# A change to a kernel

A Trainium2 kernel in raw Bass. Each change is traced through the code before it is run; then its result is given, and at the end why.

## The inputs

From the reference program:

~~~python
D_MODEL = 2048
BATCH = 1
SEQ = 256
DEPTH = 1
CHUNK = 64
Q_BLOCK = 128
MIX_WIDTH = D_MODEL
EPS = 1e-6
MLA_HEADS = 8
MLA_Q_LORA = 512
MLA_KV_LORA = 256
MLA_NOPE = 128
MLA_ROPE = 64
MLA_V = 128
ROPE_BASE = 10000.0
SB_HEADS = 8
SB_DIM = 64
FOX_HEADS = 8
FOX_DIM = 64
IN_SIZES = (MLA_Q_LORA, MLA_KV_LORA, MLA_ROPE, 3 * SB_HEADS * SB_DIM, 3 * FOX_HEADS * FOX_DIM, FOX_HEADS)
IN_WIDTH = MLA_Q_LORA + MLA_KV_LORA + MLA_ROPE + 3 * SB_HEADS * SB_DIM + 3 * FOX_HEADS * FOX_DIM + FOX_HEADS
OUT_SIZES = (MLA_HEADS * MLA_V, SB_HEADS * SB_DIM, FOX_HEADS * FOX_DIM)
D_FF = 4 * D_MODEL
kernel_name = 'hybrid_mla_stickbreak_fox_block'
_drawn_inputs = setup_inputs
def setup_inputs(seed: int = 0) -> dict:
    key = jax.random.key(seed)
    ks = jax.random.split(key, 20)
    n = jax.random.normal
    f32 = jnp.float32
    L, D = DEPTH, D_MODEL
    return {
        'x': n(ks[0], (BATCH, SEQ, D), f32),
        'c': n(ks[1], (BATCH, D), f32),
        'w_ada': n(ks[2], (L, D, 6 * D), f32) * (0.5 * D ** -0.5),
        'b_ada': n(ks[3], (L, 6 * D), f32) * 0.01,
        'norm_mix': 1.0 + 0.02 * n(ks[4], (L, D), f32),
        'w_in': n(ks[5], (L, D, IN_WIDTH), f32) * D ** -0.5,
        'q_norm': 1.0 + 0.02 * n(ks[6], (L, MLA_Q_LORA), f32),
        'w_uq': n(ks[7], (L, MLA_Q_LORA, MLA_HEADS * (MLA_NOPE + MLA_ROPE)), f32) * MLA_Q_LORA ** -0.5,
        'kv_norm': 1.0 + 0.02 * n(ks[8], (L, MLA_KV_LORA), f32),
        'w_ukv': n(ks[9], (L, MLA_KV_LORA, MLA_HEADS * (MLA_NOPE + MLA_V)), f32) * MLA_KV_LORA ** -0.5,
        'b_forget': 0.1 * n(ks[10], (L, FOX_HEADS), f32),
        'out_norm': 1.0 + 0.02 * n(ks[11], (L, MIX_WIDTH), f32),
        'w_out': n(ks[12], (L, MIX_WIDTH, D), f32) * MIX_WIDTH ** -0.5,
        'norm_ffn': 1.0 + 0.02 * n(ks[13], (L, D), f32),
        'w_ff1': n(ks[14], (L, D, D_FF), f32) * D ** -0.5,
        'w_ff2': n(ks[15], (L, D_FF, D), f32) * D_FF ** -0.5,
        'final_norm': 1.0 + 0.02 * n(ks[16], (D,), f32),
    }
def setup_inputs(seed=0):
    import zlib
    import numpy as np
    out = dict(_drawn_inputs(seed))
    spreads = {}
    factors = {'b_ada': 2.997,
     'norm_mix': 8.0,
     'q_norm': 8.0,
     'kv_norm': 8.0,
     'b_forget': 8.0,
     'out_norm': 21.845,
     'norm_ffn': 16.76,
     'final_norm': 24.563}
    for name, (base, spread) in spreads.items():
        noise = np.random.default_rng([zlib.crc32(name.encode()), seed]).standard_normal(out[name].shape)
        drawn = base * np.exp(spread * noise) if base else spread * noise
        out[name] = __import__('jax').numpy.asarray(drawn.astype(out[name].dtype))
    for name, factor in factors.items():
        out[name] = (out[name] * factor).astype(out[name].dtype)
    return out
~~~

## The kernel

This version passes the check below. Parts that the changes do not touch are left out, as marked.

~~~python
from contextlib import ExitStack
import numpy as np
import concourse.bass as bass
from concourse import mybir
P = 128
D, S, FF = 2048, 256, 8192
EPS = 1e-6
KT = D // P
H, QL, KVL, NOPE, ROPE, VD = 8, 512, 256, 128, 64, 128
DH = 64
CHUNK, ROPE_BASE = 64, 10000.0
MASKED = -1e30
BW = 512
UK = 2
UC = UK * BW
RING = 4
# ... lines 17 to 19 left out
U_UQ, U_UKV = 3 * (QL // P // UK), 4 * (KVL // P // UK)
U_LAT = U_UQ + U_UKV
LAT_ENDS = [1, 3, 5, 6, 7, 8, 9]
U_OUT = (D // BW) * (KT // UK)
HALF = FF // 2 // P
U_FF1 = (FF // 2 // BW) * (KT // UK)
U_FF2 = (D // BW) * (HALF // UK)
# ... lines 27 to 29 left out
UNITS = B_FF + 2 * (U_FF1 + U_FF2)
ADA = 4
SH_A, SC_A, G_A, SH_M, SC_M, G_M = range(6)
PARTS = (1, 1, 2, 2, 2)
PART_AT = (0, 1, 2, 4, 6, 8)
# ... lines 35 to 38 left out
def ada_of(a):
    if A_GA <= a < A_GM:
        m, half = (a - A_GA, 1) if a < A_X else (a - A_X, 0) if a < A_OUT else (a - A_X - 24, 1)
        return (G_A, SH_M, SC_M)[m // KT], m % KT, half
    pair, side, half = a // 4, a % 2, a % 4 // 2
    if a < A_GA:
        return (SC_A, SH_A)[side], pair, half
    return G_M, pair % 8 * 2 + side, half
# ... lines 47 to 53 left out
USE_FF1A, USE_FF2A, USE_FF1B, USE_FF2B, USE_END = 47, 55, 59, 67, 71
READY_XS, READY_ROT, READY_FFN, READY_END = 1, 2, 3, 4
R_MIX, R_CQ, R_CKV, R_O, R_FFN = 0, 8, 10, 11, 19
C_C, C_B, C_MIX, C_FFN, C_OUT, C_FIN, C_QN, C_KVN, C_BF, C_ONE, C_ID = np.cumsum(
    [0, D // P, 6 * KT, KT, KT, KT, KT, QL // P, KVL // P, 1, P]).tolist()
C_END = C_ID + P
K_ROT, K_COS, K_SIN, K_TRI, K_NEG, K_SEL, K_BF = np.cumsum([0, P, S, S, P, P, H]).tolist()
K_END = K_BF + 4 * P // 2
# ... lines 62 to 64 left out
AT_SB, AT_FX, AT_ML = 0, H, 2 * H
LAT_OF = ((0, 1), (2, 3), (4, 5), (6,), (7,), (8,), (9,))
# ... lines 67 to 80 left out
def hybrid_block(nc, xt_in, cols_in, consts_in, w_ada, weights, out):
    ctx = ExitStack()
    with ctx:
        def sb(name, shape, dt=F32, at=ctx):
            return at.enter_context(nc.sbuf_tensor(name, shape, dt))
        def sem(name):
            return ctx.enter_context(nc.semaphore(name))
        raw = sb("raw", [P, RING, UK, BW])
        w_hi = sb("w_hi", [P, RING, UK, BW], F32R)
        w_lo = sb("w_lo", [P, RING, UK, BW], F32R)
        xT = sb("xT", [P, KT, S])
        ada = sb("ada", [P, ADA, D // 2])
        c_rep = sb("c_rep", [P, D])
        tmp = sb("tmp", [P, 4, S])
        tmp2 = sb("tmp2", [P, 4, S])
        cols = sb("cols", [P, C_END])
        mod = sb("mod", [P, 6, KT])
        c_act = sb("c_act", [P, KT])
# ... lines 99 to 105 stand in the diff
        hss = sb("hss", [P, 2, HEADS])
        hy = sb("hy", [P, 2, HEADS])
        ht = sb("ht", [P, 2, HEADS])
        mx = sb("mx", [P, SOFT, 2])
        with ExitStack() as r:
            q_nope = sb("q_nope", [P, H, S], F32, r)
            k_nope = sb("k_nope", [P, H, S], F32, r)
            q_rope = sb("q_rope", [P, H // 2, S], F32, r)
            foxA = sb("foxA", [P, S], F32, r)
            foxG = sb("foxG", [P, S], F32, r)
# ... lines 116 to 122 stand in the diff
                qk = sb("qk", [P, 16, S], F32, v)
# ... lines 124 to 130 stand in the diff
            with ExitStack() as v:
                lat = sb("lat", [P, 6, 2, S], F32R, v)
            with ExitStack() as v:
                free = sb("free", [P, 3 * 1024], F32, v)
                pt = sb("pt", [P, 2, 3 * P], F32, v)
                el = sb("el", [P, 2, 3 * P], F32, v)
                sp = sb("sp", [P, 2, 3 * P], F32, v)
        act = sb("act", [P, HALF, 2, S], F32R)
        ssq = sb("ssq", [P, 4, S])
        sq = sb("sq", [P, 4, S])
        squares = (tmp, tmp2, sq, ssq)
        rope_raw = tmp
# ... lines 143 to 146 left out
        packed = consts[:, K_BF:K_END].bitcast(BF16)
# ... lines 148 to 150 left out
        probs = [scratch(tmp)[:, i * 384:i * 384 + 384] for i in range(2)]
        ps = [ctx.enter_context(nc.psum_tensor(f"ps{i}", [P, 4, 512], F32)) for i in range(2)]
        ld_cols, ld_const, ld_out = sem("ld_cols"), sem("ld_const"), sem("ld_out")
        ld_x = [sem(f"ld_x{i}") for i in range(4)]
        raw_full = [sem(f"raw_full{i}") for i in range(RING)]
        ada_full = [sem(f"ada_full{i}") for i in range(ADA)]
        hi_done = sem("hi_done")
        lo_pool, lo_vec = sem("lo_pool"), sem("lo_vec")
        unit_used = sem("unit_used")
        psum_ready = sem("psum_ready")
        psum_free = sem("psum_free")
# ... lines 162 to 165 left out
        t_done = sem("t_done")
        lat_summed = sem("lat_summed")
        one_added = sem("one_added")
        gain_ready = sem("gain_ready")
        zeroed = sem("zeroed")
        x_new = sem("x_new")
        sq_done = sem("sq_done")
        ssq_done = sem("ssq_done")
# ... lines 174 to 180 stand in the diff
        forget_step = sem("forget_step")
        neg_f_ready = sem("neg_f_ready")
        fox_filled = sem("fox_filled")
        fox_b_ready = sem("fox_b_ready")
        q_scaled = sem("q_scaled")
        kr_term, kr_turned, rope_turned, latent_read = sem("kr_term"), sem("kr_turned"), sem("rope_turned"), sem("latent_read")
        newton = sem("newton")
        ln_step = sem("ln_step")
# ... lines 189 to 200 left out
        def split(use):
            if USE_OUT <= use < USE_FFN:
                return (ps[0][:, 2:4, :], ps[1][:, 0:2, :])[(use - USE_OUT) % 2]
            return ps[use % 2][:, 0:2, :]
        def quarters(banks):
            return banks.rearrange("p b (h t) -> p (b h) t", h=2)
        def set_of(use):
            return quarters(split(use))
        latents = ps[0][:, 0:2, :]
        def in_use(p, b):
            return USE_IN + 8 * p + b + (1 if USE_IN + 8 * p + b >= USE_LST else 0)
        def lo_ready(u):
            return (lo_pool, u + 1) if u < B_FF else (lo_vec, u - B_FF + 1)
        crep_ps = [ps[h][:, 2:4, :].rearrange("p b n -> p (b n)") for h in range(2)]
# ... lines 215 to 221 left out
        def part_psum(b, use):
            return split(use) if b in V_BLOCKS else set_of(use)
        def ada_in_part(p, b):
            if p + 1 == len(PARTS):
                return range(A_GA + 3 * b, A_GA + 3 * b + 3)
            first, n = 8 * PART_AT[p + 1], 8 * PARTS[p + 1]
            over = 7 if PARTS[p] == 1 else 6
            return range(first + min(n, -(-n * b // over)), first + min(n, -(-n * (b + 1) // over)))
        def scaled(n):
            return n - 16 if n >= R_FFN else n - 8
        def z_bank(i):
            return ps[1][:, i % 3, :]
        def score_bank(j):
            return (ps[1][:, 0, :], ps[1][:, 1, :], ps[0][:, 0, :])[j % 3]
        def out_group(j):
            return j // 4 if j < H else 2 + (j - H) // 2
        def group_bank(g):
            return ps[1][:, 2 + g % 2, :]
        def soft_place(j):
            return AT_FX + j
        def late_bank(pair):
            return ps[0][:, 1, :] if pair < 4 else ps[0][:, pair % 2, :]
        @block.sync
        def _(sp):
            def load_unit(u):
                slot = u % RING
                if u >= RING:
                    sp.wait_ge(*lo_ready(u - RING))
                sp.dma_start(raw[:, slot, :, :].rearrange("p k n -> p (k n)"),
                             weights[u, :, :]).then_inc(raw_full[slot], 16)
            def load_ada(a):
                slot = a % ADA
                if a >= ADA:
                    sp.wait_ge(ada_done, a - ADA + 1)
                sp.dma_start(ada[:, slot, :], w_ada[a, :, :]).then_inc(ada_full[slot], 16)
            sp.dma_start(cols[:, :], cols_in).then_inc(ld_cols, 16)
            load_ada(0)
            for b in range(4):
                sp.dma_start(xT[:, 4 * b:4 * b + 4, :].rearrange("p k t -> p (k t)"),
                             xt_in[:, 4 * b * S:(4 * b + 4) * S]).then_inc(ld_x[b], 16)
            for a in range(1, ADA):
                load_ada(a)
            load_unit(0)
            for a in range(ADA, 8):
                load_ada(a)
            for u in range(1, RING):
                load_unit(u)
# ... lines 269 to 275 stand in the diff
                    for _ in range(n):
                        load_unit(u)
                        u += 1
            ahead = A_X
            for t in range(STEPS):
                while ahead < ada_at(t).stop + ADA:
                    load_ada(ahead)
                    ahead += 1
                for v in LAT_OF[t - 1] if 1 <= t < H else (-4, -3, -2, -1) if t == 0 else ():
# ... lines 285 to 294 left out
            for j in range(4):
                sp.wait_ge(result_ready, 4 * j + 4)
                src = (tmp, tmp2, sq, ssq)[j]
                sp.dma_start(out[:, 4 * j * S:(4 * j + 4) * S], scratch(src)).then_inc(ld_out, 16)
            sp.wait_ge(ld_out, 64)
        @block.scalar
        def _(sc):
            def hi(u0, step, it, j):
                slot = (u0 + j) % RING
                sc.wait_ge(raw_full[slot], 16 * ((u0 + j) // RING + 1) + (16 * step // RING) * it)
                if u0 + j >= RING:
                    sc.wait_ge(unit_used, u0 + j - RING + 1 + step * it)
                sc.activation(w_hi[:, slot, :, :], raw[:, slot, :, :], ACT.Copy).then_inc(hi_done, 1)
            def square(blocks, it, blk, added):
                sc.wait_ge(x_new, 4 * blocks + 8 * it)
                if added:
                    sc.wait_ge(ssq_done, added)
                sc.activation(sq[:, :, :], xT[:, blk:blk + 4, :], ACT.Square).then_inc(sq_done, 1)
            def square_tiles(blocks, added):
                sc.wait_ge(ssq_done, added)
                for n in range(4):
                    sc.wait_ge(x_new, 4 * blocks - 3 + n)
                    sc.activation(sq[:, n, :], xT[:, KT - 4 + n, :], ACT.Square).then_inc(sq_done, 1)
# ... lines 318 to 322 left out
            def mix_operand(j):
                sc.wait_ge(gain_ready, j + 1)
                sc.wait_ge(*((xn_first, 1) if j < 2 else (xn_rest, j // 2)))
                if j >= 2:
                    sc.wait_ge(op_lo, j - 1)
                else:
                    sc.wait_ge(psum_ready, READY_XS)
                for k in range(2):
                    ins = sc.activation(tmp[:, 2 * (j % 2) + k, :], xn[:, 2 * j + k, :], ACT.Identity,
                                        bias=mod[:, SH_A, 2 * j + k:2 * j + k + 1],
                                        scale=gain[:, 2 * j + k:2 * j + k + 1])
                ins.then_inc(t_done, 1)
                sc.wait_ge(t_done, j + 1)
                sc.activation(hT[:, 2 * j:2 * j + 2, 0, :], tmp[:, 2 * (j % 2):2 * (j % 2) + 2, :],
                              ACT.Copy).then_inc(op_hi, 1)
            def operand_hi(n, dst, bias):
                sc.wait_ge(t_ready, scaled(n) + 1)
                t = tmp[:, 2 * (n % 2):2 * (n % 2) + 2, :]
                if bias is None:
                    sc.activation(dst[:, :, 0, :], t, ACT.Copy).then_inc(op_hi, 1)
# ... lines 343 to 347 left out
            sc.activation(c_act[:, :], cols[:, C_C:C_C + KT], ACT.Exp, scale=-1.0).then_inc(silu_step, 1)
            for b in range(4):
                sc.wait_ge(ld_x[b], 16)
                sc.activation(squares[b][:, :, :], xT[:, 4 * b:4 * b + 4, :], ACT.Square).then_inc(sq_done, 1)
            hi(0, 0, 0, 0)
            rough(1)
            for u in range(1, RING):
# ... lines 355 to 357 left out
            for p, n in enumerate(PARTS):
                for b in range(BLOCKS):
# ... lines 360 to 364 left out
                    elif b == 3:
                        sc.wait_ge(part_done, 8 * p + 2)
                        sc.activation(sq[:, :, :], pT[:, T_CQ:T_CQ + 4, :], ACT.Square).then_inc(sq_done, 1)
                        sc.activation(tmp2[:, 0:2, :], pT[:, T_CKV:T_CKV + 2, :], ACT.Square).then_inc(sq_done, 1)
# ... lines 369 to 372 left out
                    if p + 1 == len(PARTS) and b == 4:
# ... lines 374 to 380 left out
                        sc.activation(qk[:, 0:4, :], qk[:, 0:4, :], ACT.Copy, scale=DH ** -0.5).then_inc(q_scaled, 1)
                    if p + 1 == len(PARTS) and b == 7:
                        sc.wait_ge(part_done, 8 * p + 6)
                        sc.activation(qk[:, 8:12, :], qk[:, 8:12, :], ACT.Copy, scale=DH ** -0.5).then_inc(q_scaled, 1)
# ... lines 385 to 387 left out
                    if p == 0:
                        sc.wait_ge(unit_used, b + 1)
                        sc.activation(part_dest(b), part_psum(b, in_use(0, b)), ACT.Copy).then_inc(part_done, 1)
                        sc.wait_ge(part_done, b + 1)
                        sc.sem_inc(psum_free, 1)
            operand_hi(R_CQ + 2, lat[:, 4:6, :, :], None)
            sc.wait_ge(forget_step, 6)
            sc.activation(foxG[32:32 + H, :], foxA[0:H, :], ACT.Copy, scale=-1.0).then_inc(neg_f_ready, 1)
            dests = [q_nope[:, 0:4, :], q_nope[:, 4:8, :], rope_raw[:, :, :], k_nope[:, 0:4, :],
                     k_nope[:, 4:8, :], v_mla[:, :, 0:BW], v_mla[:, :, BW:2 * BW]]
            def read_latent(n):
                sc.wait_ge(unit_used, B_LAT + LAT_OF[n][-1] + 1)
# ... lines 400 to 428 left out
            def copy_pt(j):
                sc.wait_ge(probs_turned, j + 1)
                sc.wait_ge(out_ready, H - 1 + j)
                sc.activation(pt[:, j % 2, :], score_bank(j)[:, 0:3 * P], ACT.Copy).then_inc(probs_copied, 1)
            def square_outputs(n):
# ... lines 434 to 439 left out
                sc.activation(scratch(tmp2).rearrange("p (q c) -> p q c", q=2), o_tok[:, :, c:c + BW],
# ... lines 441 to 446 left out
            def out_hi(pair):
                sc.wait_ge(out_turned, pair + 1)
                for k in range(2):
                    kt = (2 * pair + k + 8) % KT
                    dst = oT[:, kt - 8, 0, :] if pair < 4 else hT[:, kt, 0, :]
                    ins = sc.activation(dst, late_bank(pair)[:, k * S:(k + 1) * S], ACT.Copy,
                                        scale=cols[:, C_OUT + kt:C_OUT + kt + 1])
                ins.then_inc(op_hi, 1)
# ... lines 455 to 490 left out
            sc.activation(crep_ps[1], c_rep[:, D // 2:D], ACT.Copy).then_inc(c_back, 1)
# ... lines 492 to 500 left out
                if j in (13, 17, 25):
                    b = (13, 17, 25).index(j)
                    square(b + 1, 0, 4 * b, b)
            square_tiles(4, 3)
            rough(3)
            for j in range(8):
                if j == 0:
                    sc.wait_ge(ada_done, A_GM)
# ... lines 509 to 522 stand in the diff
                def down(it, last=False):
                    for b in range(2):
                        for j in range(16):
                            if not (last and b == 1 and j >= 16 - LAG):
                                hi(base + U_FF1 + LAG, 32, it, 16 * b + j)
                        if last and b == 1:
                            square_tiles(12, 6)
                        elif half == 1:
                            square(8 + b + 1, it, 4 * b + 8 * it, 3 + b + 2 * it)
                if half == 0:
                    for it in range(2):
                        down(it)
                else:
                    down(0)
                    down(1, last=True)
            rough(4)
        @block.gpsimd
        def _(gp):
            def add_squares(n):
                gp.wait_ge(sq_done, n)
                gp.tensor_tensor(ssq[:, :, :], ssq[:, :, :], sq[:, :, :], ALU.add).then_inc(ssq_done, 1)
            def lo(u):
                slot = u % RING
                gp.wait_ge(hi_done, u + 1)
                gp.tensor_tensor(w_lo[:, slot, :, :], raw[:, slot, :, :],
                                 w_hi[:, slot, :, :].bitcast(F32), ALU.subtract).then_inc(lo_pool, 1)
            for u in range(U_IN):
                lo(u)
                if u in (3, 11, 15):
                    b = (3, 11, 15).index(u) + 1
                    gp.wait_ge(rstd_ready, 1)
                    gp.tensor_tensor(xn[:, 4 * b:4 * b + 4, :], xT[:, 4 * b:4 * b + 4, :],
                                     rstd[:, 0, :].unsqueeze(1).to_broadcast([P, 4, S]),
                                     ALU.mult).then_inc(xn_rest, 1)
# ... lines 557 to 564 left out
            def fox_operand(n):
                if n >= 2:
                    gp.wait_ge(scores_done, H + n - 1)
                gp.tensor_scalar(foxB[:, n % 2, :], foxG[:, :], consts[:, K_SEL + n:K_SEL + n + 1], None,
                                 ALU.mult).then_inc(fox_b_ready, 1)
            cos4 = consts[:, K_COS:K_COS + S].unsqueeze(1).to_broadcast([P, 4, S])
# ... lines 571 to 578 left out
            gp.tensor_tensor(q_rope[:, :, :], rope_raw[:, :, :], cos4, ALU.mult).then_inc(rope_term, 1)
# ... lines 580 to 583 left out
            gp.tensor_tensor(q_rope[:, :, :], q_rope[:, :, :], tmp2[:, :, :], ALU.add).then_inc(rope_done, 1)
            for n in range(2, H):
                fox_operand(n)
            for n, at in enumerate((AT_SB, AT_FX)):
                gp.wait_ge(head_scaled, n + 1)
                for q in range(2):
                    o = o_tok[:, q, H * VD + n * BW:H * VD + (n + 1) * BW].rearrange("p (h d) -> p h d", d=DH)
                    gp.tensor_tensor(o, o, hss[:, q, at:at + H].unsqueeze(2).to_broadcast([P, H, DH]),
                                     ALU.mult).then_inc(normed, 1)
# ... lines 593 to 605 left out
        def _(ve):
            def lo(u):
                slot = u % RING
                ve.wait_ge(hi_done, u + 1)
                ve.tensor_tensor(w_lo[:, slot, :, :], raw[:, slot, :, :],
                                 w_hi[:, slot, :, :].bitcast(F32), ALU.subtract).then_inc(lo_vec, 1)
            def ada_tile(a):
                slot = a % ADA
# ... lines 614 to 623 left out
                ve.wait_ge(ada_full[slot], 16 * (a // ADA + 1))
# ... lines 625 to 633 left out
            def invert(n, halves=1):
                y, t, r = y0[:, 0:halves, :], tmp2[:, 0:halves, :], rstd[:, 0:halves, :]
                ve.wait_ge(root_done, n)
                ve.scalar_tensor_tensor(out=t, in0=y, scalar=-0.5, in1=y, op0=ALU.mult,
                                        op1=ALU.mult).then_inc(newton, 1)
                ve.wait_ge(newton, 2 * n - 1)
                ve.tensor_tensor(t, t, r, ALU.mult).then_inc(newton, 1)
                ve.wait_ge(newton, 2 * n)
                ve.scalar_tensor_tensor(out=r, in0=t, scalar=1.5, in1=y, op0=ALU.add,
                                        op1=ALU.mult).then_inc(rstd_ready, 1)
                ve.wait_ge(rstd_ready, n)
            def make_gain(g, c, k0, n, last):
                ve.wait_ge(ada_done, last + 1)
                ve.tensor_tensor(gain[:, k0:k0 + n], mod[:, g, k0:k0 + n], cols[:, c + k0:c + k0 + n],
                                 ALU.mult).then_inc(gain_ready, 1)
            def slot_of(n):
                return tmp[:, 2 * (n % 2):2 * (n % 2) + 2, :]
            def scaled_pair(n, src, g, half):
                if n >= 2:
                    ve.wait_ge(op_lo, n - 1)
                for k in range(2):
                    ins = ve.scalar_tensor_tensor(out=slot_of(n)[:, k, :], in0=src[:, k, :], scalar=g[:, k:k + 1],
                                                  in1=rstd[:, half, :], op0=ALU.mult, op1=ALU.mult)
                ins.then_inc(t_ready, 1)
            def operand_lo(n, dst, bias):
                ve.wait_ge(op_hi, n + 1)
                if bias is None:
                    ve.tensor_tensor(dst[:, :, 1, :], slot_of(n), dst[:, :, 0, :].bitcast(F32),
                                     ALU.subtract).then_inc(op_lo, 1)
                else:
                    for k in range(2):
                        ins = ve.scalar_tensor_tensor(out=dst[:, k, 1, :], in0=slot_of(n)[:, k, :],
                                                      scalar=bias[:, k:k + 1], in1=dst[:, k, 0, :].bitcast(F32),
                                                      op0=ALU.add, op1=ALU.subtract)
                    ins.then_inc(op_lo, 1)
# ... lines 669 to 672 left out
            def add_block(p, b):
                use, dst = in_use(p, b), part_dest(b)
                if p == 1 and b == 0:
                    ve.wait_ge(psum_free, USE_IN + 9)
                ve.wait_ge(part_done, 8 if p == 1 else 8 * (p - 1) + b + 1)
                ve.wait_ge(unit_used, 8 * PART_AT[p] + PARTS[p] * (b + 1))
                ve.tensor_tensor(dst, dst, part_psum(b, use), ALU.add).then_inc(part_done, 1)
                ve.wait_ge(part_done, 8 * p + b + 1)
                ve.sem_inc(psum_free, 1)
            def gate_block(use, used, step, blocks, blk, g, it):
                ve.wait_ge(unit_used, used + step * it)
                for n in range(4):
                    x = xT[:, blk + n, :]
                    ins = ve.scalar_tensor_tensor(out=x, in0=set_of(use)[:, n, :], scalar=mod[:, g, blk + n:blk + n + 1],
                                                  in1=x, op0=ALU.mult, op1=ALU.add).then_inc(x_new, 1)
                ve.wait_ge(x_new, 4 * blocks + 4 + 8 * it)
                ve.sem_inc(psum_free, 1)
            ve.sem_inc(psum_free, 1)
            ve.wait_ge(ld_cols, 16)
            for n, g in enumerate((SC_A, SC_M)):
                ve.tensor_scalar(plus_one[:, n * KT:(n + 1) * KT], cols[:, C_B + KT * g:C_B + KT * g + KT], 1.0, None,
                                 ALU.add).then_inc(one_added, 1)
            ve.wait_ge(silu_step, 1)
            den = small[:, 0:KT]
            ve.tensor_scalar(den, c_act[:, :], 1.0, None, ALU.add).then_inc(silu_step, 1)
# ... lines 698 to 700 left out
            ve.tensor_tensor(c_act[:, :], cols[:, C_C:C_C + KT], den, ALU.mult).then_inc(silu_step, 1)
            ve.wait_ge(one_added, 2)
            def mix_gain(j):
                ve.wait_ge(ada_done, 8 * j + 8)
                for k in range(2 * j, 2 * j + 2):
                    ins = ve.tensor_scalar(gain[:, k:k + 1], mod[:, SC_A, k:k + 1],
                                           cols[:, C_MIX + k:C_MIX + k + 1], None, ALU.mult)
                ins.then_inc(gain_ready, 1)
            def mix_lo(j):
                ve.wait_ge(op_hi, j + 1)
                ve.tensor_tensor(hT[:, 2 * j:2 * j + 2, 1, :], tmp[:, 2 * (j % 2):2 * (j % 2) + 2, :],
                                 hT[:, 2 * j:2 * j + 2, 0, :].bitcast(F32), ALU.subtract).then_inc(op_lo, 1)
            def latent_means():
# ... lines 714 to 716 left out
                for k, n_feat in enumerate((QL, KVL)):
                    ins = ve.tensor_scalar(rstd[:, k, :], banks[:, 0, k * S:(k + 1) * S], 1.0 / n_feat, EPS,
                                           ALU.mult, ALU.add)
                ins.then_inc(mean_done, 1)
                ve.wait_ge(ld_const, 16)
                ve.tensor_tensor(sp[:, 0, 0:S], pT[:, T_KR, :], consts[:, K_COS:K_COS + S], ALU.mult).then_inc(kr_term, 1)
                ve.wait_ge(kr_turned, 1)
                ve.tensor_tensor(sp[:, 1, 0:S], banks[:, 1, 0:S], consts[:, K_SIN:K_SIN + S],
                                 ALU.mult).then_inc(kr_term, 1)
                ve.wait_ge(kr_term, 2)
                ve.sem_inc(psum_free, 1)
                ve.tensor_tensor(pT[:, T_KR, :], sp[:, 0, 0:S], sp[:, 1, 0:S], ALU.add).then_inc(rope_done, 1)
# ... lines 729 to 736 left out
            ve.sem_inc(psum_free, 1)
            ada_tile(3)
            invert(1)
            ve.tensor_tensor(xn[:, 0:4, :], xT[:, 0:4, :], rstd[:, 0, :].unsqueeze(1).to_broadcast([P, 4, S]),
                             ALU.mult).then_inc(xn_first, 1)
# ... lines 742 to 745 left out
            for p, n in enumerate(PARTS):
                last = p + 1 == len(PARTS)
                for b in range(BLOCKS):
# ... lines 749 to 764 left out
                    if last and b == 3:
                        ve.tensor_scalar(fx, pT[0:H, T_F, :], cols[0:H, C_BF:C_BF + 1], None,
                                         ALU.add).then_inc(forget_step, 1)
# ... lines 768 to 783 left out
            ve.tensor_tensor_scan(foxA[0:H, :], cols[0:H, C_ONE:C_ONE + 1].to_broadcast([H, S]), fx, 0.0,
                                  ALU.mult, ALU.add).then_inc(forget_step, 1)
            sin4 = consts[:, K_SIN:K_SIN + S].unsqueeze(1).to_broadcast([P, 4, S])
            def softplus(i):
# ... lines 788 to 790 left out
                ve.scalar_tensor_tensor(out=sp[:, i % 2, :], in0=z_bank(i)[:, 0:3 * P], scalar=0.0,
                                        in1=el[:, i % 2, :], op0=ALU.max, op1=ALU.add).then_inc(softplus_done, 1)
# ... lines 793 to 797 left out
            def read_group(n):
                ready, src, c, heads = ((4, ps[1][:, 3, :], H * VD, 4), (8, ps[1][:, 3, :], H * VD + 4 * DH, 4),
# ... lines 800 to 803 left out
                ve.wait_ge(out_ready, ready)
# ... lines 805 to 807 left out
            def sum_outputs(n):
                at, heads = ((AT_SB, 8), (AT_FX, 8), (AT_ML, 4), (AT_ML + 4, 4))[n]
                ve.wait_ge(out_squared, n + 1)
                ve.tensor_reduce(hss[:, :, at:at + heads],
                                 scratch(tmp2).rearrange("p (q h d) -> p q h d", q=2, h=heads), AX.X,
                                 ALU.add).then_inc(out_summed, 1)
            def head_mean(n, at, count, feats):
                h, r, t = hss[:, :, at:at + count], row[:, :, at:at + count], ht[:, :, at:at + count]
                ve.scalar_tensor_tensor(out=t, in0=r, scalar=EPS, in1=r, op0=ALU.mult,
                                        op1=ALU.mult).then_inc(head_step, 1)
                ve.wait_ge(head_step, n)
                return ve.scalar_tensor_tensor(out=h, in0=h, scalar=1.0 / feats, in1=t, op0=ALU.mult, op1=ALU.add)
            def head_newton(n, at, count):
                h, y, t = hss[:, :, at:at + count], hy[:, :, at:at + count], ht[:, :, at:at + count]
                ve.wait_ge(head_ln, (n // 4) * 2 + 2)
                ve.scalar_tensor_tensor(out=t, in0=y, scalar=-0.5, in1=y, op0=ALU.mult,
                                        op1=ALU.mult).then_inc(head_step, 1)
                ve.wait_ge(head_step, n + 1)
                ve.tensor_tensor(t, t, h, ALU.mult).then_inc(head_step, 1)
                ve.wait_ge(head_step, n + 2)
                ve.scalar_tensor_tensor(out=h, in0=t, scalar=1.5, in1=y, op0=ALU.add,
                                        op1=ALU.mult).then_inc(head_scaled, 1)
            def out_lo(pair):
                ve.wait_ge(op_hi, R_O + pair + 1)
                for k in range(2):
                    kt = (2 * pair + k + 8) % KT
                    dst = oT[:, kt - 8, :, :] if pair < 4 else hT[:, kt, :, :]
                    ins = ve.scalar_tensor_tensor(
                        out=dst[:, 1, :], in0=late_bank(pair)[:, k * S:(k + 1) * S],
                        scalar=cols[:, C_OUT + kt:C_OUT + kt + 1], in1=dst[:, 0, :].bitcast(F32),
                        op0=ALU.mult, op1=ALU.subtract)
                ins.then_inc(op_lo, 1)
            for t in range(STEPS):
# ... lines 841 to 847 left out
                if t == H:
                    ve.wait_ge(psum_ready, READY_ROT)
                    ve.tensor_tensor(tmp2[:, :, :], quarters(latents), sin4, ALU.mult).then_inc(rope_turned, 1)
# ... lines 851 to 854 left out
                if t == H + 4:
# ... lines 856 to 858 left out
                    ve.tensor_scalar(h, h, 1.0 / DH, EPS, ALU.mult, ALU.add).then_inc(head_step, 1)
# ... lines 860 to 883 left out
            for n in range(H):
                for q in range(2):
                    o = o_tok[:, q, n * VD:(n + 1) * VD]
                    ins = ve.tensor_scalar(o, o, hss[:, q, AT_ML + n:AT_ML + n + 1], None, ALU.mult)
                if n % 2 == 1:
                    ins.then_inc(normed_mla, 1)
# ... lines 890 to 892 left out
            def gate_out(b):
                gate_block(USE_OUT + b, B_OUT + OUT_ENDS[b], 0, b, 4 * b, G_A, 0)
# ... lines 895 to 902 left out
            make_gain(SC_M, C_FFN, 0, KT, A_GM - 1)
            ve.wait_ge(gain_ready, 9)
            ve.wait_ge(psum_ready, READY_FFN)
            mean(USE_FFN, 1, 0, D).then_inc(mean_done, 1)
            ve.wait_ge(mean_done, 3)
            ve.sem_inc(psum_free, 1)
            invert(3)
            for j in range(9):
                if j < 8:
# ... lines 912 to 917 stand in the diff
                for it in range(8):
                    for j in range(8):
                        lo(base + LAG + 8 * it + j)
                        if half == 0 and j == 1 and it == 0:
                            ve.wait_ge(c_kept, 2)
# ... lines 923 to 936 stand in the diff
                use2 = (USE_FF2A, USE_FF2B)[half]
                if half == 0:
                    ve.wait_ge(ada_done, A_END)
                def down(it, last=False):
                    for b in range(2):
# ... lines 942 to 949 stand in the diff
                else:
                    down(0)
                    down(1, last=True)
            ve.wait_ge(psum_ready, READY_END)
            mean(USE_END, 0, 0, D).then_inc(mean_done, 1)
            invert(4)
            for k in range(KT):
                dst = (tmp, tmp2, sq, ssq)[k // 4]
                ve.scalar_tensor_tensor(out=dst[:, k % 4, :], in0=xT[:, k, :], scalar=cols[:, C_FIN + k:C_FIN + k + 1],
                                        in1=rstd[:, 0, :], op0=ALU.mult, op1=ALU.mult).then_inc(result_ready, 1)
        @block.tensor
        def _(pe):
            def take(use):
                if use >= 1:
                    pe.wait_ge(psum_free, use)
            def unit(u, banks, rhs, kt0, ready, first, last):
                slot = u % RING
                acc = quarters(banks)
                pe.wait_ge(*ready)
                pe.wait_ge(hi_done, u + 1)
                for k in range(UK):
                    for n in range(4):
                        w = w_hi[:, slot, k, n * P:(n + 1) * P]
                        for half in range(2):
                            pe.matmul(acc[:, n, :], w, rhs[:, kt0 + k, half, :],
                                      start=first and k == 0 and n % 2 == 0 and half == 0, stop=False,
                                      skip_group_check=True)
                pe.wait_ge(*lo_ready(u))
                for k in range(UK):
                    for n in range(4):
# ... lines 980 to 985 stand in the diff
                pe.wait_ge(hi_done, u + 1)
                for k in range(UK):
                    for t in range(2):
                        for half in range(2):
                            pe.matmul(acc[:, t, :], lhs[:, kt0 + k, half, t * P:(t + 1) * P], w_hi[:, slot, k, :],
                                      start=first and k == 0 and half == 0, stop=False, skip_group_check=True)
                pe.wait_ge(*lo_ready(u))
                for k in range(UK):
                    for t in range(2):
                        ins = pe.matmul(acc[:, t, :], lhs[:, kt0 + k, 0, t * P:(t + 1) * P], w_lo[:, slot, k, :],
                                        start=False, stop=last and k == UK - 1, skip_group_check=True)
                ins.then_inc(unit_used, 1)
            def product(u0, units, use, rhs, kt0, ready, turned=False):
                take(use)
                for j in range(units):
                    (turned_unit if turned else unit)(u0 + j, split(use), rhs, kt0 + UK * j, ready(j), j == 0,
                                                      j == units - 1)
            def residual_sums(use, bank, added, squares):
                s = ps[use % 2][:, bank, 0:S]
# ... lines 1005 to 1007 left out
                for k in range(4):
                    pe.wait_ge(sq_done, squares + k + 1)
                    ins = pe.matmul(s, ones, sq[:, k, :], start=False, stop=(k == 3))
                ins.then_inc(psum_ready, 1)
            pe.wait_ge(ld_cols, 16)
            pe.wait_ge(silu_step, 4)
            for h in range(2):
                for k in range(8):
                    ins = pe.matmul(crep_ps[h][:, k * P:(k + 1) * P],
                                    c_act[:, 8 * h + k:8 * h + k + 1].to_broadcast([P, P]), ident,
                                    start=True, stop=True)
                ins.then_inc(c_spread, 1)
            for k in range(KT):
                if k % 4 == 0:
                    pe.wait_ge(sq_done, k // 4 + 1)
                ins = pe.matmul(ps[0][:, 0, 0:S], ones, squares[k // 4][:, k % 4, :], start=(k == 0), stop=(k == KT - 1))
            ins.then_inc(psum_ready, 1)
            for p, n in enumerate(PARTS):
                for b in range(BLOCKS):
                    product(8 * PART_AT[p] + n * b, n, in_use(p, b), hT, 2 * PART_AT[p],
                            lambda j: (op_lo, PART_AT[p] + j + 1), turned=b in V_BLOCKS)
                    if p + 1 == len(PARTS) and b == 3:
                        take(USE_LST)
                        banks = split(USE_LST)
                        pe.wait_ge(sq_done, 5)
                        for k in range(4):
                            ins = pe.matmul(banks[:, 0, 0:S], ones, sq[:, k, :], start=(k == 0), stop=False,
                                            skip_group_check=True)
                        ins.then_inc(lat_summed, 1)
                        pe.wait_ge(sq_done, 6)
                        for k in range(2):
                            ins = pe.matmul(banks[:, 0, S:2 * S], ones, tmp2[:, k, :], start=False, stop=(k == 1),
                                            skip_group_check=True)
                        ins.then_inc(lat_summed, 1)
                        pe.wait_ge(ld_const, 16)
                        pe.matmul(banks[:, 1, 0:S], consts[:, K_ROT:K_ROT + P], pT[:, T_KR, :], start=True,
                                  stop=True).then_inc(kr_turned, 1)
            def latent(n):
                if n:
                    pe.wait_ge(latent_read, n)
                else:
                    pe.wait_ge(psum_free, USE_OUT)
                units = LAT_OF[n]
                for j, v in enumerate(units):
                    (turned_unit if n >= 5 else unit)(B_LAT + v, latents, lat, (0 if n < 3 else 4) + UK * j,
                                                      (op_lo, R_CQ + j + 1 if n < 3 else R_CKV + 1),
                                                      j == 0, j == len(units) - 1)
            def rotate_queries():
                pe.wait_ge(latent_read, 7)
                for b in range(2):
                    ins = pe.matmul(latents[:, b, :], consts[:, K_ROT:K_ROT + P],
                                    rope_raw[:, 2 * b:2 * b + 2, :], start=True, stop=True)
                ins.then_inc(psum_ready, 1)
            def stick_scores(i):
# ... lines 1062 to 1065 left out
                if i == 0:
                    pe.wait_ge(q_scaled, 1)
                    pe.wait_ge(psum_free, USE_OUT + 1)
# ... lines 1069 to 1073 left out
                pe.matmul(z[:, S:S + P], ident16, mask_sb, start=False, stop=True,
                          skip_group_check=True).then_inc(scores_done, 1)
            def stick_sums(i):
# ... lines 1077 to 1081 left out
                pe.matmul(z[:, S:S + P], triangle, e[:, S:S + P], start=False, stop=True,
                          skip_group_check=True).then_inc(sums_done, 1)
# ... lines 1084 to 1094 left out
            def soft_scores(j):
# ... lines 1096 to 1112 left out
                for q in range(2):
                    for m, (lhs, rhs) in enumerate(terms):
                        pe.matmul(s[:, q * P:(2 * q + 1) * P], lhs[:, q * P:(q + 1) * P], rhs[:, 0:(q + 1) * P],
                                  start=q == 0 and m == 0, stop=False, skip_group_check=True)
                    ins = pe.matmul(s[:, 2 * q * P:(2 * q + 1) * P], ident16, mask, start=False, stop=q == 1,
                                    skip_group_check=True)
                ins.then_inc(scores_done, 1)
            def turn(j):
                pe.wait_ge(probs_ready, j + 1)
                for b in range(3):
                    ins = pe.transpose(score_bank(j)[:, b * P:(b + 1) * P], probs[j % 2][:, b * P:(b + 1) * P], ident)
                ins.then_inc(probs_turned, 1)
            def soft_weigh(j):
                g, n, d = out_group(j), j % H, DH if j < H else VD
                v = v_fx if j < H else v_mla
                first = j % (4 if j < H else 2) == 0
                at = 0 if first else j % (4 if j < H else 2) * 2 * d
                pe.wait_ge(probs_copied, j + 1)
                if first:
# ... lines 1132 to 1134 left out
            def out_turn(pair):
                if pair < 4:
                    pe.wait_ge(normed, 2 * (pair // 2) + 2)
                    if pair:
                        pe.wait_ge(op_lo, R_O + pair)
                else:
                    pe.wait_ge(normed_mla, pair - 3)
                    pe.wait_ge(op_lo, R_O + pair - 1)
                for k in range(2):
                    kt = (2 * pair + k + 8) % KT
                    for q in range(2):
                        c = k * S + q * P
                        ins = pe.transpose(late_bank(pair)[:, c:c + P], o_tok[:, q, kt * P:(kt + 1) * P], ident)
                ins.then_inc(out_turned, 1)
            def out_unit(j):
                b, k = OUT_BLOCK[j], OUT_K[j]
                if k == 0:
                    take(USE_OUT + b)
# ... lines 1153 to 1156 left out
                unit(B_OUT + j, split(USE_OUT + b), oT if k < 4 else hT, 2 * (k % 4), (op_lo, R_O + k + 1),
# ... lines 1158 to 1183 left out
            for j in range(2, U_OUT):
                if j in (7, 8):
                    out_turn(2 * j - 10)
                    out_turn(2 * j - 9)
                out_unit(j)
            take(USE_FFN)
            residual_sums(USE_FFN, 1, 3, 9)
            for half in range(2):
# ... lines 1192 to 1200 stand in the diff
    return np.asarray(v).reshape(-1, P).T
def shape_constants():
    c = np.zeros((P, K_END), np.float32)
    m = np.arange(P)
    low = m % ROPE < ROPE // 2
    c[m[low] + ROPE // 2, K_ROT + m[low]] = -1.0
    c[m[~low] - ROPE // 2, K_ROT + m[~low]] = 1.0
    inv = np.float32(ROPE_BASE) ** (-np.arange(0, ROPE, 2, dtype=np.float32) / np.float32(ROPE))
# ... lines 1209 to 1217 left out
    c[:, K_BF:K_END] = np.ascontiguousarray(halves).view(np.float32)
# ... lines 1219 to 1221 left out
def units_of(w):
    k, n = w.shape
    return w.reshape(k // (UK * P), UK, P, n // BW, BW).transpose(3, 0, 2, 1, 4).reshape(-1, P, UC)
def kernel(x, c, w_ada, b_ada, norm_mix, w_in, q_norm, w_uq, kv_norm, w_ukv, b_forget,
# ... lines 1226 to 1237 left out
    parts = [w_in[UK * P * at:UK * P * (at + n)] for at, n in zip(PART_AT, PARTS)]
# ... lines 1239 to 1247 left out
    ada = a(w_ada)[0].T.reshape(6, KT, P, D)
# ... lines 1249 to 1258 left out
    xt = a(x)[0].reshape(S, KT, P).transpose(2, 1, 0).reshape(P, -1)
    arrays = {"xt": xt, "cols": cols, "consts": shape_constants(), "ada": ada, "weights": weights}
# ... lines 1261 to 1263 left out
    y = nc.dram_tensor("y", (P, KT * S), F32, kind="ExternalOutput").ap()
# ... lines 1265 to 1267 left out
    return np.ascontiguousarray(got.reshape(P, KT, S).transpose(2, 1, 0).reshape(1, S, D))
~~~

## The check

Each version is built for the chip and then run in the instruction-level simulator with its race detector on. The run must end, and the outputs must be finite and agree with the reference within bounds. A version can fail by a data race, a semaphore race, a deadlock, NaN or inf, wrong values, a read of memory that it has not written, or a refusal by the build. The simulator fills memory that was never written with NaN and refuses most reads of bytes that still belong to an earlier tile.

## Change 1, to the kernel above

~~~diff
--- before.py
+++ after.py
@@ -99,7 +99,7 @@
         gain = sb("gain", [P, KT])
         plus_one = sb("plus_one", [P, 2 * KT])
         half_sum = sb("half_sum", [P, 2])
-        part_sum = sb("part_sum", [P, 6 * KT - 8])
+        part_sum = sb("part_sum", [P, 6 * KT])
         rstd = sb("rstd", [P, 2, S])
         small = sb("small", [P, KT])
         row = sb("row", [P, 2, HEADS])
@@ -116,7 +116,6 @@
             foxB = sb("foxB", [P, 2, S], F32, r)
             v_mla = sb("v_mla", [P, 2, H * VD], F32, r)
         hT = sb("hT", [P, KT, 2, S], F32R)
-        sb("apart", [P, 32])
         with ExitStack() as r:
             pT = sb("pT", [P, 8, S], F32, r)
             with ExitStack() as v:
@@ -124,7 +123,7 @@
             oT = sb("oT", [P, 8, 2, S], F32R, r)
             v_sb = sb("v_sb", [P, 2, BW], F32, r)
             v_fx = sb("v_fx", [P, 2, BW], F32, r)
-            consts = sb("consts", [P, K_END + 8], F32, r)
+            consts = sb("consts", [P, K_END], F32, r)
             with ExitStack() as v:
                 xn = sb("xn", [P, KT, S], F32, v)
             o_tok = sb("o_tok", [P, 2, D], F32, r)
@@ -174,7 +173,7 @@
         mean_done, root_done, rstd_ready = sem("mean_done"), sem("root_done"), sem("rstd_ready")
         t_ready = sem("t_ready")
         op_hi, op_lo = sem("op_hi"), sem("op_lo")
-        relu_done, relu2, squared = sem("relu_done"), sem("relu2"), sem("squared")
+        half_read, summed, relu2, x_half = sem("half_read"), sem("summed"), sem("relu2"), sem("x_half")
         act_hi, act_lo = sem("act_hi"), sem("act_lo")
         part_done = sem("part_done")
         rope_term, rope_done = sem("rope_term"), sem("rope_done")
@@ -269,7 +268,7 @@
             u = RING
             for p, n in enumerate(PARTS):
                 if p + 2 == len(PARTS):
-                    sp.dma_start(consts[:, 0:K_END], consts_in).then_inc(ld_const, 16)
+                    sp.dma_start(consts[:, :], consts_in).then_inc(ld_const, 16)
                 for b in range(BLOCKS):
                     for a in ada_in_part(p, b):
                         load_ada(a)
@@ -509,14 +508,10 @@
                 operand_hi(R_FFN + j, hT[:, 2 * j:2 * j + 2, :, :], mod[:, SH_M, 2 * j:2 * j + 2])
             for half in range(2):
                 base = B_FF + half * (U_FF1 + U_FF2)
-                use1 = (USE_FF1A, USE_FF1B)[half]
                 for it in range(4):
                     for b in range(2):
                         for j in range(8):
                             hi(base + LAG, 16, it, 8 * b + j)
-                        sc.wait_ge(unit_used, base + 8 * b + 8 + 16 * it)
-                        sc.wait_ge(squared, 8 * half + b + 2 * it)
-                        sc.activation(tmp[:, :, :], set_of(use1 + b + 2 * it), ACT.Relu).then_inc(relu_done, 1)
                         sc.wait_ge(relu2, 8 * half + b + 1 + 2 * it)
                         sc.activation(act[:, 4 * b + 8 * it:4 * b + 8 * it + 4, 0, :], tmp2[:, :, :],
                                       ACT.Copy).then_inc(act_hi, 1)
@@ -912,6 +907,19 @@
                     norm_t(R_FFN, j)
                 if j:
                     norm_lo(R_FFN, SH_M, j - 1)
+            def gate_halves(use, used, step, blocks, blk, it):
+                ve.wait_ge(unit_used, used + step * it)
+                for n in range(4):
+                    x = xT[:, blk + n, :]
+                    ve.scalar_tensor_tensor(out=x, in0=ps[use % 2][:, n, S:2 * S], scalar=mod[:, G_M, blk + n:blk + n + 1],
+                                            in1=x, op0=ALU.mult, op1=ALU.add).then_inc(x_half, 1)
+                for n in range(4):
+                    x = xT[:, blk + n, :]
+                    ve.wait_ge(x_half, 4 * (blocks - 4) + 8 * it + n + 1)
+                    ve.scalar_tensor_tensor(out=x, in0=ps[use % 2][:, n, 0:S], scalar=mod[:, G_M, blk + n:blk + n + 1],
+                                            in1=x, op0=ALU.mult, op1=ALU.add).then_inc(x_new, 1)
+                ve.wait_ge(x_new, 4 * blocks + 4 + 8 * it)
+                ve.sem_inc(psum_free, 1)
             for half in range(2):
                 base = B_FF + half * (U_FF1 + U_FF2)
                 use1 = (USE_FF1A, USE_FF1B)[half]
@@ -923,14 +931,15 @@
                         if half == 0 and j % 2 == 1:
                             ada_tile(A_GM + 4 * it + j // 2)
                     n = 8 * half + it + 1
-                    ve.wait_ge(relu_done, n)
+                    ve.wait_ge(half_read, n)
+                    ve.tensor_tensor(tmp[:, :, :], tmp[:, :, :], ps[(use1 + it) % 2][:, :, S:2 * S],
+                                     ALU.add).then_inc(summed, 1)
+                    ve.wait_ge(summed, n)
+                    ve.sem_inc(psum_free, 1)
                     if n > 1:
                         ve.wait_ge(act_lo, n - 1)
-                    ve.scalar_tensor_tensor(out=tmp2[:, :, :], in0=set_of(use1 + it), scalar=0.0, in1=tmp[:, :, :],
+                    ve.scalar_tensor_tensor(out=tmp2[:, :, :], in0=tmp[:, :, :], scalar=0.0, in1=tmp[:, :, :],
                                             op0=ALU.max, op1=ALU.mult).then_inc(relu2, 1)
-                    ve.wait_ge(relu2, n)
-                    ve.sem_inc(psum_free, 1)
-                    ve.sem_inc(squared, 1)
                     ve.wait_ge(act_hi, n)
                     ve.tensor_tensor(act[:, 4 * it:4 * it + 4, 1, :], tmp2[:, :, :],
                                      act[:, 4 * it:4 * it + 4, 0, :].bitcast(F32), ALU.subtract).then_inc(act_lo, 1)
@@ -942,8 +951,8 @@
                         for j in range(16):
                             if not (last and b == 1 and j >= 16 - LAG):
                                 lo(base + U_FF1 + LAG + 32 * it + 16 * b + j)
-                        gate_block(use2 + b + 2 * it, base + U_FF1 + 16 * b + 16, 32, 4 + 4 * half + b,
-                                   4 * b + 8 * it, G_M, it)
+                        gate_halves(use2 + b + 2 * it, base + U_FF1 + 16 * b + 16, 32, 4 + 4 * half + b,
+                                    4 * b + 8 * it, it)
                 if half == 0:
                     for it in range(2):
                         down(it)
@@ -980,6 +989,25 @@
                         ins = pe.matmul(acc[:, n, :], w_lo[:, slot, k, n * P:(n + 1) * P], rhs[:, kt0 + k, 0, :],
                                         start=False, stop=last and k == UK - 1, skip_group_check=True)
                 ins.then_inc(unit_used, 1)
+            def wide_unit(u, acc, rhs, kt0, ready, first, last):
+                slot = u % RING
+                pe.wait_ge(*ready)
+                pe.wait_ge(hi_done, u + 1)
+                for k in range(UK):
+                    for n in range(4):
+                        pe.matmul(acc[:, n, :], w_hi[:, slot, k, n * P:(n + 1) * P],
+                                  rhs[:, kt0 + k, :, :].rearrange("p h t -> p (h t)"),
+                                  start=first and k == 0, stop=False, skip_group_check=True)
+                pe.wait_ge(*lo_ready(u))
+                for k in range(UK):
+                    for n in range(4):
+                        ins = pe.matmul(acc[:, n, 0:S], w_lo[:, slot, k, n * P:(n + 1) * P], rhs[:, kt0 + k, 0, :],
+                                        start=False, stop=last and k == UK - 1, skip_group_check=True)
+                ins.then_inc(unit_used, 1)
+            def wide_product(u0, units, use, rhs, ready):
+                take(use)
+                for j in range(units):
+                    wide_unit(u0 + j, ps[use % 2], rhs, UK * j, ready(j), j == 0, j == units - 1)
             def turned_unit(u, acc, lhs, kt0, ready, first, last):
                 slot = u % RING
                 pe.wait_ge(*ready)
@@ -1192,9 +1220,9 @@
                 base = B_FF + half * (U_FF1 + U_FF2)
                 use1, use2 = ((USE_FF1A, USE_FF2A), (USE_FF1B, USE_FF2B))[half]
                 for b in range(8):
-                    product(base + 8 * b, 8, use1 + b, hT, 0, lambda j: (op_lo, R_FFN + j + 1))
+                    wide_product(base + 8 * b, 8, use1 + b, hT, lambda j: (op_lo, R_FFN + j + 1))
                 for b in range(4):
-                    product(base + U_FF1 + 16 * b, 16, use2 + b, act, 0, lambda j: (act_lo, 8 * half + j // 2 + 1))
+                    wide_product(base + U_FF1 + 16 * b, 16, use2 + b, act, lambda j: (act_lo, 8 * half + j // 2 + 1))
             take(USE_END)
             residual_sums(USE_END, 0, 6, 16)
 def feature_columns(v):
~~~

### Trace

1. Hunks in order.
 - SBUF sizes: `part_sum` goes from `[P, 88]` to `[P, 96]` (KT = 16).
 - The `apart` spacer of 128 bytes per partition goes.
 - `consts` loses 8 columns.
 - Semaphores: `relu_done`, `squared` go; `half_read`, `summed`, `x_half` come; `relu2` stays.
 - Sync: the constants DMA writes `consts[:, :]`.
 - Scalar FF1 loop: `use1`, two waits and the Relu from PSUM into `tmp` are deleted.
 - Vector: `gate_halves` is new, with two passes over `ps[use % 2]` banks 0 to 3, columns S:2S then 0:S.
 - Vector FF1: waits on `half_read`, adds PSUM columns S:2S into `tmp`, increments `summed` and `psum_free`, then squares from `tmp` alone into `tmp2`.
 - Vector down: `gate_halves` replaces `gate_block`.
 - Tensor: `wide_unit` and `wide_product` are new.
 - Tensor FFN: both `product` calls become `wide_product`.

2. Space. The change is +32 bytes for `part_sum`, -128 for `apart`, -32 for `consts`, so the sum of the three declarations shrinks. The DMA destination `consts[:, :]` is now exactly K_END wide, the same width as `consts[:, 0:K_END]` before. `packed = consts[:, K_BF:K_END]` still lies inside. No overflow comes from here.

3. Are the wide matmuls legal? `rhs[:, kt0 + k, :, :]` has shape [P, 2, 256] and flattens contiguously to 512 moving columns. The Trainium skill's PSUM page limits an output to one 2 KiB bank, 512 fp32. `acc[:, n, :]` of a `[P, 4, 512]` tensor is exactly one bank. The `w_lo` matmul writes `acc[:, n, 0:S]`, half a bank. Both fit.

4. Are the accumulation flags right? `start=first and k == 0` is issued once for each n, so once for each bank, because each n now has its own bank. In the old form two n shared a bank, hence `n % 2 == 0`. The start matmul covers all 512 columns; the later k = 1 and `w_lo` matmuls have start False and add. Arithmetic: columns 0:S hold w_hi·x_hi + w_lo·x_hi, and columns S:2S hold w_hi·x_lo. The sum of the two halves equals the old result, apart from summation order.

5. Does taking four banks collide with other users of banks 2 and 3? `crep_ps` occupies `ps[h][:, 2:4, :]`, and Scalar copies `c_rep` into `crep_ps[1]` with `c_back`. The first FF1 product has use 47, so it writes all of `ps[1]`. The readers are in `ada_tile` and around `c_kept`, whose lines are left out. The printed `ve.wait_ge(c_kept, 2)` suggests that the values move elsewhere before the later tiles, but this cannot be settled from the printed lines. It stays open.

6. Vector `gate_halves`. The first pass increments `x_half` four times. The second waits `x_half >= 4 * (blocks - 4) + 8 * it + n + 1`.
 - half 0, it 0, b 0: blocks 4, waits 1..4. b 1: blocks 5, waits 5..8.
 - half 0, it 1, b 0: waits 9..12. b 1 ends at 16.
 - half 1, it 0, b 0: blocks 8, waits 17..20. The last, it 1, b 1: blocks 9, 20 + 8 + 4 = 32.

 These match the eight calls of four increments. One PSUM input per instruction is used, within the page's limit of one. `x_new` ends at `4 * blocks + 4 + 8 * it` as in `gate_block`, so the Scalar squares see the same counts.

7. FF1 on Vector, first trip (half 0, it 0): n = 8 * 0 + 0 + 1 = 1. After eight `lo` calls it meets `ve.wait_ge(half_read, n)`, so it needs half_read >= 1. Then `tmp + ps[1][:, :, S:2S]` goes to `tmp`. The intent is evident: `tmp` should hold the columns 0:S half, put there by some other instruction that increments `half_read`.

8. Who increments `half_read`? The removed Scalar lines were `sc.wait_ge(unit_used, ...)`, `sc.wait_ge(squared, ...)` and `sc.activation(tmp[:, :, :], set_of(...), ACT.Relu).then_inc(relu_done, 1)`. Nothing was added in their place. After the change the Scalar body is `hi` eight times, then `sc.wait_ge(relu2, 8 * half + b + 1 + 2 * it)`, then the `act` copy. In the added lines `half_read` appears only in the declaration and in the Vector wait. Could an omitted line increment it? The declaration is new in this diff, and omitted lines are untouched by it, so an omitted line using that name would have had no such semaphore before. The count therefore stays 0.

9. Following the stall for n = 1. Vector is held at `half_read >= 1`. Its later `summed`, `psum_free` and `relu2` increments are never issued. Scalar, after its first eight `hi` calls, waits `relu2 >= 1`, which only that Vector instruction supplies. Tensor can finish use 47. Use 48 may start, since use 46's release is already counted, but its units need `hi_done` beyond what Scalar has issued. Sync's later loads wait on `lo_vec`, held by Vector. `result_ready` never comes, so the last wait on `ld_out` cannot be met.

10. Does Vector surely reach that wait? Its eight `lo` calls need `hi_done` from Scalar's first eight `hi` calls plus the LAG ones issued before. Those need `raw_full` and `unit_used` from Tensor, and neither depends on `half_read`. So Vector reaches it unless something has already failed. The removed `unit_used` wait leaves the add no direct wait behind the matmul, but `unit_used` still orders it, through Scalar's eighth `hi` and Vector's eighth `lo`.

11. Weighing. The certain fault is a wait on a semaphore that nothing increments, met at the first FF1 block on every schedule. A PSUM conflict over banks 2 and 3 is only possible and rests on unseen lines. Wrong values from an unfilled `tmp` cannot occur, because the add never runs. The forecast is that the run stops with Vector waiting on `half_read` and Scalar waiting on `relu2`.

Verdict before the run: it deadlocks (chance of passing: 3 in 100).

### Result

The version deadlocked.

~~~text
DeadlockException: Deadlock detected!
simulate(): machine quiescent with 42 timeline(s) still parked — deadlock:
  core 0 I-1946: parked on SemWait { wait: SyncWait { sync_type: semaphore, id: 143, ant_name: Some("relu2"), wait_mode: sem_ge_imm, wait_value: Some(1), wait_reg: None }, receive_overhead_ns: 8 }
  core 0 I-2997: parked on SemWait { wait: SyncWait { sync_type: semaphore, id: 133, ant_name: Some("sq_done"), wait_mode: sem_ge_imm, wait_value: Some(14), wait_reg: None }, receive_overhead_ns: 35 }
  core 0 I-4043: parked on SemWait { wait: SyncWait { sync_type: semaphore, id: 141, ant_name: Some("half_read"), wait_mode: sem_ge_imm, wait_value: Some(1), wait_reg: None }, receive_overhead_ns: 7 }
  core 0 I-631: parked on SemWait { wait: SyncWait { sync_type: semaphore, id: 117, ant_name: Some("lo_vec"), wait_mode: sem_ge_imm, wait_value: Some(13), wait_reg: None }, receive_overhead_ns: 0 }
  core 0 I-8295: parked on SemWait { wait: SyncWait { sync_type: semaphore, id: 115, ant_name: Some("hi_done"), wait_mode: sem_ge_imm, wait_value: Some(119), wait_reg: None }, receive_overhead_ns: 29 }
[cut]
~~~

## Why change 1 failed

Another version passed the same check. Against the failing version:

~~~diff
--- before.py
+++ after.py
@@ -508,10 +508,15 @@
                 operand_hi(R_FFN + j, hT[:, 2 * j:2 * j + 2, :, :], mod[:, SH_M, 2 * j:2 * j + 2])
             for half in range(2):
                 base = B_FF + half * (U_FF1 + U_FF2)
+                use1 = (USE_FF1A, USE_FF1B)[half]
                 for it in range(4):
                     for b in range(2):
                         for j in range(8):
                             hi(base + LAG, 16, it, 8 * b + j)
+                        sc.wait_ge(unit_used, base + 8 * b + 8 + 16 * it)
+                        if half or it or b:
+                            sc.wait_ge(relu2, 8 * half + b + 2 * it)
+                        sc.activation(tmp[:, :, :], ps[(use1 + b) % 2][:, :, 0:S], ACT.Copy).then_inc(half_read, 1)
                         sc.wait_ge(relu2, 8 * half + b + 1 + 2 * it)
                         sc.activation(act[:, 4 * b + 8 * it:4 * b + 8 * it + 4, 0, :], tmp2[:, :, :],
                                       ACT.Copy).then_inc(act_hi, 1)
~~~

The rule comes from the code: a `wait_ge` for 1 or more can pass only if some instruction raises its semaphore. The change deletes Scalar's `sc.activation(tmp[:, :, :], set_of(use1 + b + 2 * it), ACT.Relu).then_inc(relu_done, 1)` and makes Vector wait on a new name, `ve.wait_ge(half_read, n)`. Nothing increments `half_read`, so Vector parks at n = 1 (I-4043).

Scalar then parks at `relu2` >= 1 (I-1946), which only the held Vector code supplies.

The other values agree. Before stopping, Scalar and Vector handled 12 units from `B_FF` (LAG, worked out as 4, plus 8). Sync therefore waits `lo_vec` >= 13. With `B_FF` = 64 + 10 + 32 = 106, `hi_done` stops at 118 and Tensor waits for 119. The `sq_done` >= 14 wait is likely Pool's `add_squares`, downstream of the same stall.

In the passing kernel `relu_done` had its producer. The repair restores one: Scalar waits on `unit_used`, copies columns 0:S into `tmp` and increments `half_read`. Its added `relu2` wait asks for the count that the wait before the previous `act` copy already had, so that order, which keeps `tmp` from being overwritten before Vector has squared it, held without it. The increment cures the fault, and the copy gives `tmp` the half that the add needs.

A chip would hang too: the Trainium skill's page on debugging hangs lists unsatisfiable semaphore waits as a cause. Not run on one.

The trace in hindsight. Step 8 decided it: `half_read` is declared and awaited but never incremented, and an untouched line cannot use a name that the diff introduces. Step 9 followed this to Scalar's `relu2` >= 1, Sync's `lo_vec` and Tensor's `hi_done` in use 48. The message agrees: unit 118 is the fifth unit of use 48, whose first is 106 + 8 = 114.



Step 5 left open, for want of the omitted lines, whether the four-bank products collide with `crep_ps`. The passing version keeps those products and passed, so in the simulator that doubt is closed; the chip is not settled by it. The same holds for the flags of step 4 and the `x_half` counts of step 6, which recount to 32. The repair's `unit_used` wait asks for the count that Scalar's eighth `hi` had already waited for, so step 10's order behind the matmul held without it.

To carry over. When a change replaces a semaphore between two engines with a new name and removes the producing instruction, look for an increment of the new name on the other engine, and for whatever was to fill the buffer that the consumer now reads.
